# A change to a kernel

A Trainium2 kernel in Tile for eight cores. Each change is traced through the code before it is run; then its result is given, and at the end why.

## The inputs

From the reference program:

~~~python
D_MODEL = 1024
BATCH = 1
SEQ = 512
DEPTH = 1
RET_HEADS = 4
RET_V_DIM = D_MODEL // 2 // RET_HEADS
RET_QK_DIM = RET_V_DIM // 2
RET_CHUNK = 128
ATT_HEAD_DIM = 64
ATT_HEADS = D_MODEL // 2 // ATT_HEAD_DIM
DILATED_CONFIGS = ((128, 1), (512, 4), (2048, 16))
N_EXPERTS = 16
EC_CAPACITY_FACTOR = 2
D_FF_EXPERT = 2048
RET_QK_W = RET_HEADS * RET_QK_DIM
RET_V_W = RET_HEADS * RET_V_DIM
ATT_W = ATT_HEADS * ATT_HEAD_DIM
MIX_WIDTH = RET_V_W + ATT_W
IN_PROJ_WIDTH = 2 * RET_QK_W + 2 * RET_V_W + 3 * ATT_W
RMS_EPS = 1e-6
GN_EPS = 1e-5
MASK_VALUE = -1e30
kernel_name = "hybrid_retention_dilated_attn_ec_moe"
_drawn_inputs = setup_float32
def setup_float32(seed: int = 0) -> dict:
    key = jax.random.key(0)
    ks = jax.random.split(key, 20)
    f32 = jnp.float32
    D, F, E = D_MODEL, D_FF_EXPERT, N_EXPERTS
    nrm = lambda k, shape, s: jax.random.normal(k, shape, f32) * s
    base_logit = jnp.log(2.0 ** (5.0 + jnp.arange(RET_HEADS, dtype=f32)) - 1.0)
    return {
        "x": nrm(ks[0], (BATCH, SEQ, D), 1.0),
        "c": nrm(ks[1], (BATCH, D), 1.0),
        "w_ada": nrm(ks[2], (DEPTH, D, 6 * D), 0.5 * D ** -0.5),
        "b_ada": nrm(ks[3], (DEPTH, 6 * D), 0.01),
        "g_pre_mix": 1.0 + nrm(ks[4], (DEPTH, D), 0.01),
        "g_post_mix": 1.0 + nrm(ks[5], (DEPTH, D), 0.01),
        "g_pre_ffn": 1.0 + nrm(ks[6], (DEPTH, D), 0.01),
        "g_post_ffn": 1.0 + nrm(ks[7], (DEPTH, D), 0.01),
        "w_in": nrm(ks[8], (DEPTH, D, IN_PROJ_WIDTH), D ** -0.5),
        "ret_decay_fwd": base_logit[None] + nrm(ks[9], (DEPTH, RET_HEADS), 0.1),
        "ret_decay_bwd": base_logit[None] + nrm(ks[10], (DEPTH, RET_HEADS), 0.1),
        "w_out": nrm(ks[11], (DEPTH, MIX_WIDTH, D), MIX_WIDTH ** -0.5),
        "w_router": nrm(ks[12], (DEPTH, D, E), D ** -0.5),
        "w_gate_e": nrm(ks[13], (DEPTH, E, D, F), D ** -0.5),
        "w_up_e": nrm(ks[14], (DEPTH, E, D, F), D ** -0.5),
        "w_down_e": nrm(ks[15], (DEPTH, E, F, D), F ** -0.5),
    }
def setup_float32(seed=0):
    import zlib
    import numpy as np
    out = dict(_drawn_inputs(seed))
    spreads = {}
    factors = {'g_pre_mix': 4.082, 'g_post_mix': 3.37, 'g_post_ffn': 8.0}
    for name, (base, spread) in spreads.items():
        noise = np.random.default_rng([zlib.crc32(name.encode()), seed]).standard_normal(out[name].shape)
        drawn = base * np.exp(spread * noise) if base else spread * noise
        out[name] = __import__('jax').numpy.asarray(drawn.astype(out[name].dtype))
    for name, factor in factors.items():
        out[name] = (out[name] * factor).astype(out[name].dtype)
    return out
def setup_inputs():
    return {k: jnp.asarray(v).astype(jnp.bfloat16) for k, v in setup_float32(0).items()}
~~~

## The kernel

This version passes the check below. Parts that the changes do not touch are left out, as marked.

~~~python
import math
import concourse.bass as bass
from concourse import mybir
BF = mybir.dt.bfloat16
F32 = mybir.dt.float32
I32 = mybir.dt.int32
A = mybir.AluOpType
AF = mybir.ActivationFunctionType
AX = mybir.AxisListType
KB = 1024
NW = 7
CHUNKS = ((0, 512), (512, 256), (768, 256))
# ... lines 13 to 22 left out
def kernel(tc, ins, outs):
    nc = tc.nc
    out = outs[0]
    G = [list(range(8))]
    pid_sp = nc.sync.partition_id()
    pid_v = nc.vector.partition_id()
    nsync = mybir.DependencyInfo(mybir.DependencyClass.Sync, mybir.DependencyReason.DATA)
    with (
        tc.sbuf_pool(name="big", bufs=1) as big,
        tc.sbuf_pool(name="per", bufs=1) as per,
        tc.psum_pool(name="ps", bufs=8) as pp,
    ):
        def at(off, shape, dt, name):
            return big.tile(shape, dt, name=name, offset=off)
        def psum(name, dt=F32, n=512):
            return pp.tile([128, n], dt, name=name, tag="ps")
        G0, U0, G1, U1, D = 0, 32 * KB, 64 * KB, 96 * KB, 128 * KB
        o = U1
        vecs = at(o, [128, 128], BF, "vecs"); o += 256
# ... lines 42 to 85 stand in the diff
        moda = per.tile([128, 48], F32, name="moda")
        affa = per.tile([128, 4, 16], F32, name="affa")
        x1f = per.tile([128, 512], F32, name="x1f")
        gvf = per.tile([128, 512], F32, name="gvf")
        selT = per.tile([128, 4, 128], BF, name="selT")
        xeT = per.tile([128, 8, 2, 64], BF, name="xeT")
        hT = per.tile([128, 2, 16, 64], BF, name="hT")
        gat = per.tile([128, 4], F32, name="gat")
        gcol = per.tile([128, 1], F32, name="gcol")
        nc.scalar.dma_start(out=vecs[0:8, :], in_=ins["c"][0].rearrange("(k p) -> k p", p=128))
        for i, nm in enumerate(("g_pre_mix", "g_post_mix", "g_pre_ffn", "g_post_ffn")):
# ... lines 97 to 102 stand in the diff
            nc.sync.dma_start(out=wada[i][:], in_=wa_src[:, :, 256 * i:256 * i + 256])
        wi_src = ins["w_in"][0].rearrange("(k p) n -> p k n", p=128)
        hr = pid_sp // 2
        offs = (1536 + 64 * pid_sp, 64 * hr, 2048 + 64 * pid_sp, 256 + 64 * hr, 2560 + 64 * pid_sp, 512 + 64 * pid_sp,
                1024 + 64 * pid_sp)
        for j, of in enumerate(offs):
            nc.sync.dma_start(out=win[:, :, 64 * j:64 * j + 64], in_=wi_src[:, :, bass.ds(of, 64)])
        for i, nm in enumerate(("ret_decay_fwd", "ret_decay_bwd")):
            nc.sync.dma_start(out=dz[:, i:i + 1], in_=ins[nm][0:1, bass.ds(hr, 1)].to_broadcast([128, 1]))
        wq = []
        def wload(dst, src):
            ins_ = nc.sync.dma_start(out=dst, in_=src)
            if len(wq) >= DEPTH:
                tc.add_manual_dep(ins_.ins, wq[-DEPTH].ins.name, nsync, reason="bounded prefetch depth")
            wq.append(ins_)
        wg = {}
        def load_gu(e, which, base):
            src = ins["w_gate_e" if which == 0 else "w_up_e"][0, e].rearrange("(k p) f -> p k f", p=128)
            for fh in range(2):
                for k in range(8):
# ... lines 123 to 128 stand in the diff
        nc.sync.dma_start(out=wr[:], in_=ins["w_router"][0].rearrange("(k p) n -> p k n", p=128))
        load_gu(0, 1, U0)
        nc.gpsimd.memset(onf[:], 1.0)
# ... lines 132 to 137 stand in the diff
        nslope = per.tile([128, 1], F32, name="nslope")
        nc.vector.tensor_copy(nslope[:], slt[:, bass.ds(pid_v, 1)])
        nc.gpsimd.iota(dS[:], pattern=[[1, 7], [4, 128]], base=-3, channel_multiplier=-4,
                       allow_small_or_imprecise_dtypes=True)
        nc.gpsimd.iota(dI[:], pattern=[[1, 128]], base=512, channel_multiplier=-1)
        slot = per.tile([128, 64], F32, name="slot")
        nc.gpsimd.iota(slot[:], pattern=[[1, 64]], base=0, channel_multiplier=0, allow_small_or_imprecise_dtypes=True)
        nc.scalar.activation(tmp1[:], dS[:], AF.Abs)
        nc.vector.tensor_scalar(tmp2[:], tmp1[:], 64.0, -1e30, A.is_gt, A.mult)
        m0 = m01[:, 0:128]
        m1 = m01[:, 128:256]
        ad3 = tmp1[:, 3, :]
        nc.vector.tensor_single_scalar(dI[:], dI[:], 3, A.bitwise_and)
        nc.vector.tensor_scalar(m0, dI[:], 0.0, None, A.is_equal)
        nc.vector.scalar_tensor_tensor(m0, ad3, 256.0, m0, A.is_le, A.add)
        nc.vector.scalar_tensor_tensor(m0, ad3, 64.0, m0, A.is_le, A.add)
        nc.vector.tensor_scalar(m1, m0, 2.0, math.log(2.0), A.is_ge, A.mult)
        nc.vector.tensor_scalar(tmp2[:, 3, :], m0, 0.0, -1e30, A.is_equal, A.mult)
        nc.vector.tensor_tensor(tmp2[:, 3, :], tmp2[:, 3, :], m1, A.add)
        nc.vector.tensor_scalar(m1, m0, 3.0, math.log(1.5), A.is_ge, A.mult)
# ... lines 158 to 163 left out
        nc.scalar.activation(ze, zn, AF.Exp, scale=-1.0)
        nc.scalar.activation(ze, ze, AF.Ln, bias=1.0)
        nc.vector.scalar_tensor_tensor(lg, z, 0.0, ze, A.min, A.subtract)
        nc.vector.tensor_scalar(nlg, lg, -1.0, None, A.mult)
        nc.vector.tensor_scalar(dst[:], dS[:], 0.0, lg[:, 0:1], A.max, A.mult)
        nc.vector.tensor_scalar(dst2[:], dS[:], 0.0, nlg[:, 1:2], A.min, A.mult)
        nc.vector.tensor_tensor(dst[:], dst[:], dst2[:], A.add)
        nc.scalar.activation(dstr[:], dst[:], AF.Exp)
        pv = psum("pv", BF, 1024)
        nc.tensor.transpose(pv[:, 0:46], vecs[0:46, :], idb[0:46, 0:46])
        nc.vector.tensor_copy(vecT[:], pv[:, 0:46])
        cT = vecT[:, 0:8]
        nc.scalar.activation(cf[:, 0, :], cT, AF.Exp, scale=-1.0)
        nc.vector.tensor_scalar(cf[:, 0, :], cf[:, 0, :], 1.0, None, A.add)
        nc.vector.reciprocal(cf[:, 1, :], cf[:, 0, :])
        nc.vector.tensor_tensor(cf[:, 2, :], cT, cf[:, 1, :], A.mult)
        nc.vector.tensor_copy(csl[:, :, 0], cf[:, 2, :])
# ... lines 181 to 195 stand in the diff
                nc.tensor.transpose(pt[:, 128 * t:128 * t + 128], x[:, t, 128 * k:128 * k + 128], idb[:])
            if k % 2:
                nc.scalar.copy(xT[k][:], pt[:, 0:512])
            else:
                nc.vector.tensor_copy(xT[k][:], pt[:, 0:512])
        pr = psum("pr")
        for t in range(4):
            nc.tensor.matmul(pr[:, 128 * t:128 * t + 128], rst[:, t:t + 1].to_broadcast([128, 128]), idf[:],
                             start=True, stop=True)
        nc.scalar.copy(rbc[:], pr[:])
        pm = psum("pm")
        for ct in range(6):
            for k in range(8):
                nc.tensor.matmul(pm[:, 2 * ct:2 * ct + 2], wada[ct // 2][:, k, 128 * (ct % 2):128 * (ct % 2) + 128],
                                 csl[:, k, :], start=k == 0, stop=k == 7)
        modm = per.tile([128, 6], F32, name="modm")
# ... lines 212 to 238 stand in the diff
                    nc.tensor.matmul(pb[:, 2 * i:2 * i + 2], win[:, k, 128 * i:128 * i + 128], shb[:, k, :],
                                     start=k == 0, stop=k == 7)
            pbv = psum("pbv")
            for k in range(8):
                nc.tensor.matmul(pbv[0:2, 0:192], shb[:, k, :], win[:, k, 256:448], start=k == 0, stop=k == 7)
            bc = per.tile([128, 4], F32, name="bc")
# ... lines 245 to 255 stand in the diff
                nc.scalar.activation(qkh[i][:], qk[i][:], AF.Identity, bias=bqk[:, i:i + 1])
                nc.vector.scalar_tensor_tensor(qkl[i][:], qk[i][:], bqk[:, i:i + 1], qkh[i][:], A.add, A.subtract)
# ... lines 258 to 295 stand in the diff
                ph, pl = pth[t % 2], ptl[t % 2]
# ... lines 297 to 302 stand in the diff
                    for l_, r_ in ((ph, vh), (pl, vh), (ph, vl)):
# ... lines 304 to 437 stand in the diff
                    nc.tensor.matmul(pab[:, 128 * t:128 * t + 128], af2[:, t, e:e + 1].to_broadcast([128, 128]), idf[:],
                                     start=True, stop=True)
                for t in range(4):
# ... lines 441 to 447 stand in the diff
            pxe = [psum("pxe0"), psum("pxe1")]
            for d in range(8):
                for t in range(4):
                    nc.tensor.matmul(pxe[d // 4][:, 128 * (d % 4):128 * (d % 4) + 128], h2a[:, t, 128 * d:128 * d + 128],
                                     sel[:, t, :, :].rearrange("p e s -> p (e s)"), start=t == 0, stop=t == 3)
            xef = xeT[:].rearrange("p d e s -> p (d e s)")
            nc.scalar.copy(xef[:, 0:512], pxe[0][:])
            nc.vector.tensor_copy(xef[:, 512:1024], pxe[1][:])
            pst = psum("pst", BF, 1024)
            pga = psum("pga")
            for t in range(4):
                sl_ = sel[:, t, :, :].rearrange("p e s -> p (e s)")
                nc.tensor.matmul(pga[:, 0:4], sl_, afb[:, t, :], start=t == 0, stop=t == 3)
                nc.tensor.transpose(pst[:, 128 * t:128 * t + 128], sl_, idb[:])
            nc.vector.tensor_copy(selT[:].rearrange("p a b -> p (a b)"), pst[:, 0:512])
            nc.vector.tensor_copy(gat[:], pga[:, 0:4])
            nc.vector.tensor_tensor(gcol[0:64, :], gat[0:64, 0:1], gat[0:64, 2:3], A.add)
            nc.vector.tensor_tensor(gcol[64:128, :], gat[64:128, 1:2], gat[64:128, 3:4], A.add)
        load_gu(1, 0, G1)
# ... lines 467 to 469 left out
        for ci, (c0, cw) in enumerate(CHUNKS):
            nk = 1024 // cw
            for kg in range(16 // nk):
                for e in range(2):
                    t = at(o, [128, nk, cw], BF, f"wd{ci}{kg}{e}"); o += 2 * KB
                    src = ins["w_down_e"][0, e].rearrange("(k p) d -> p k d", p=128)
                    wload(t[:], src[:, nk * kg:nk * kg + nk, c0:c0 + cw])
                    for i in range(nk):
                        wd[e, ci, nk * kg + i] = t[:, i, :]
        assert o <= 192 * KB
        for e in range(2):
            for fh in range(2):
                pg_ = psum("pgt")
                pu_ = psum("pup")
# ... lines 484 to 486 left out
                            nc.tensor.matmul(dstp[:, 64 * f:64 * f + 64], wg[e, which, k, fh][:, 128 * f:128 * f + 128],
                                             xeT[:, k, e, :], start=k == 0, stop=k == 7)
                sl_ = per.tile([128, 512], BF, name="sil")
                nc.scalar.activation(sl_[:], pg_[:], AF.Silu)
                nc.vector.tensor_tensor(hT[:, e, 8 * fh:8 * fh + 8, :].rearrange("p a b -> p (a b)"), sl_[:], pu_[:],
                                        A.mult)
        o = G0
        ye = at(o, [128, 1024], BF, "ye"); o += 2 * KB
        par = [at(o + 4 * 2 * c0, [128, 4, cw], BF, f"par{ci}") for ci, (c0, cw) in enumerate(CHUNKS)]; o += 8 * KB
        moe = at(o, [128, 8, 512], BF, "moe"); o += 8 * KB
# ... lines 497 to 509 stand in the diff
                    for e in range(2):
                        nc.tensor.matmul(pd[64 * e:64 * e + 64, 0:cw], hT[:, e, k, :], wd[e, ci, k],
                                         start=k == 0, stop=k == 15)
                nc.scalar.activation(ye[:, c0:c0 + cw], pd[:, 0:cw], AF.Identity, scale=gcol[:])
                for t in range(4):
                    pc = psum("pc")
                    nc.tensor.matmul(pc[:, 0:cw], selT[:, t, :], ye[:, c0:c0 + cw], start=True, stop=True)
                    if t % 2:
                        nc.scalar.copy(par[ci][:, t, :], pc[:, 0:cw])
                    else:
                        nc.vector.tensor_copy(par[ci][:, t, :], pc[:, 0:cw])
                hp = slice(0, 64) if ci == 0 else slice(64, 128)
                hc = slice(0, 512) if ci == 0 else slice(256 * (ci - 1), 256 * ci)
                inc = cc.remote_dma_broadcast_einops(moe[hp, :, hc], par[ci][:], remote_sem=cc.sems[ci],
                                                     rearrange="R (S a) t c -> S (a t) R c", sizes={"S": 8})
                cc.wait_inc(cc.sems[ci], inc, acquire=[moe[hp, :, hc]])
                pr_ = psum("pr_")
# ... lines 527 to 539 stand in the diff
        for dh in range(2):
# ... lines 541 to 545 stand in the diff
~~~

## The check

Each version is built for the chip and then run in the instruction-level simulator with its race detector on. The run must end, and the outputs must be finite and agree with the reference within bounds. A version can fail by a data race, a semaphore race, a deadlock, NaN or inf, wrong values, a read of memory that it has not written, or a refusal by the build. The simulator fills memory that was never written with NaN and refuses most reads of bytes that still belong to an earlier tile. Tile gives a tile its slot at its first write; tiles of one tag take their slots in the order in which the code first writes them, while other ready work may be reordered; a deadlock over slots is found when the kernel is built. The race detector takes semaphore waits and drains, with what follows from them, as order. Queue order serves between TensorE's matmuls and transposes, except in the row-tile case below; on another engine it does not order a compute instruction's write after an earlier compute instruction's read, whatever the distance. It also counts as data races, when nothing orders them, two engines on one PSUM bank and 32-partition quadrant, reads included; two matmuls from different row tiles of one tiling mode into one bank and quadrant; and two Pool instructions in which different Q7 cores both read or both write the same 16 partitions, the cores being counted from each operand's start partition. A wait on an engine's compute instruction covers its earlier compute instructions. Most reads of SBUF or PSUM bytes last written under another tensor's name are refused, padding included.

## Change 1, to the kernel above

~~~diff
--- before.py
+++ after.py
@@ -42,44 +42,72 @@
         vecT = at(o, [128, 46], F32, "vecT"); o += 192
         csl = at(o, [128, 8, 2], BF, "csl"); o += 32
         cf = at(o, [128, 4, 8], F32, "cf"); o += 128
-        wada = [at(o + 4096 * i, [128, 8, 256], BF, f"wada{i}") for i in range(3)]; o += 12 * KB
-        ox = o
-        x = at(o, [128, 4, 1024], BF, "x"); o += 8 * KB
+        wada = [at(o + 4096 * i, [128, 8, 256], BF, f"wada{i}") for i in range(3)]
+        sbs = [at(o + 2 * KB * i, [128, 512], F32, f"sbs{i}") for i in range(4)]
+        rbs = [at(o + 8 * KB + 2 * KB * i, [128, 512], F32, f"rbs{i}") for i in range(2)]; o += 12 * KB
+        x = at(o, [128, 4, 1024], BF, "x")
+        vf = at(o, [128, 4, 192], F32, "vf")
+        vh = at(o + 3 * KB, [128, 4, 128], BF, "vh")
+        vl = at(o + 4 * KB, [128, 4, 128], BF, "vl")
+        sg = at(o + 5 * KB, [128, 4, 64], F32, "sg")
+        bvb = at(o + 6 * KB, [128, 192], F32, "bvb")
+        brow = at(o + 6912, [2, 192], F32, "brow"); o += 8 * KB
         win = at(o, [128, 8, NW * 64], BF, "win"); o += 7 * KB
         dS = at(o, [128, 7, 128], F32, "dS"); o += 3584
         assert o <= 128 * KB
         o = G1
-        whi = [at(o + 896 * k, [128, 448], BF, f"whi{k}") for k in range(8)]; o += 7 * KB
-        wlo = [at(o + 896 * k, [128, 448], BF, f"wlo{k}") for k in range(8)]; o += 7 * KB
+        whq = [at(o + 512 * k, [128, 256], BF, f"whq{k}") for k in range(8)]; o += 4 * KB
+        wlq = [at(o + 512 * k, [128, 256], BF, f"wlq{k}") for k in range(8)]; o += 4 * KB
+        whv = [at(o + 384 * k, [128, 192], BF, f"whv{k}") for k in range(8)]; o += 3 * KB
+        wlv = [at(o + 384 * k, [128, 192], BF, f"wlv{k}") for k in range(8)]; o += 3 * KB
         xT = [at(o + 1024 * k, [128, 512], BF, f"xT{k}") for k in range(8)]; o += 8 * KB
         rbc = at(o, [128, 512], F32, "rbc"); o += 2 * KB
-        bstr = at(o, [128, 7, 128], F32, "bstr"); o += 3584
-        dstr = at(o, [128, 7, 128], F32, "dstr"); o += 3584
         assert o <= 96 * KB
         o = D
         wout = at(o, [128, 8, 1024], BF, "wout"); o += 16 * KB
-        qk = [at(o + 2 * KB * i, [128, 512], F32, f"qk{i}") for i in range(2)]; o += 4 * KB
+        qk = [at(o + 2 * KB * i, [128, 512], F32, f"qk{i}") for i in range(2)]
+        rth = [at(o + KB * i, [128, 512], BF, f"rth{i}") for i in range(4)]; o += 4 * KB
         qkh = [at(o + KB * i, [128, 512], BF, f"qkh{i}") for i in range(2)]; o += 2 * KB
         qkl = [at(o + KB * i, [128, 512], BF, f"qkl{i}") for i in range(2)]; o += 2 * KB
-        vf = at(ox, [128, 4, 192], F32, "vf")
-        vh = at(ox + 3 * KB, [128, 4, 128], BF, "vh")
-        vl = at(ox + 4 * KB, [128, 4, 128], BF, "vl")
-        ry = at(o, [128, 4, 192], F32, "ry"); o += 3 * KB
-        tmp1 = at(o, [128, 7, 128], F32, "tmp1")
-        tmp2 = at(o + 3584, [128, 7, 128], F32, "tmp2")
-        sbs = [at(o + 2 * KB * i, [128, 512], F32, f"sbs{i}") for i in range(4)]; o += 8 * KB
+        ry1 = at(o, [128, 4, 128], F32, "ry1"); o += 2 * KB
+        ry2 = at(o, [128, 4, 64], F32, "ry2"); o += KB
+        yr1 = at(o, [64, 8, 128], F32, "yr1"); o += 4 * KB
+        yr2 = at(o, [64, 8, 64], F32, "yr2"); o += 2 * KB
+        oh = o
         pth = [at(o + KB * i, [128, 4, 128], BF, f"pth{i}") for i in range(2)]; o += 2 * KB
         ptl = [at(o + KB * i, [128, 4, 128], BF, f"ptl{i}") for i in range(2)]; o += 2 * KB
-        dst = at(o, [128, 7, 128], F32, "dst_a")
-        dst2 = at(o + 3584, [128, 7, 128], F32, "dst_b")
-        dI = at(o + 7168, [128, 128], I32, "dI")
-        m01 = at(o - 2 * KB, [128, 256], F32, "m01")
-        rth = [at(o + KB * i, [128, 512], BF, f"rth{i}") for i in range(4)]; o += 4 * KB
         rtl = [at(o + KB * i, [128, 512], BF, f"rtl{i}") for i in range(4)]; o += 4 * KB
-        assert o <= 192 * KB - 14 * KB, o
-        o = 192 * KB - 14 * KB
-        yr = at(o, [64, 8, 192], F32, "yr"); o += 6 * KB
-        h2a = at(o, [128, 4, 1024], BF, "h2a"); o += 8 * KB
+        h2a = at(oh, [128, 4, 1024], BF, "h2a")
+        ob = o
+        bstr = at(o, [128, 7, 128], F32, "bstr"); o += 3584
+        dstr = at(o, [128, 7, 128], F32, "dstr"); o += 3584
+        orow_ = o
+        grow = [at(o + 2 * KB * i, [128, 512], F32, f"grow{i}") for i in range(3)]
+        xrow = at(o + 6 * KB, [128, 512], BF, "xrow")
+        xoT = at(o + 7 * KB, [128, 8, 64], BF, "xoT")
+        yn = at(o + 8 * KB, [64, 8, 64], F32, "yn")
+        yTh = at(o + 10 * KB, [128, 8, 64], BF, "yTh")
+        yTl = at(o + 11 * KB, [128, 8, 64], BF, "yTl")
+        wx = at(o + 12 * KB, [128, 8, 16], F32, "wx")
+        wxl = at(o + 12 * KB + 512, [128, 2, 8, 16], BF, "wxl")
+        prm = at(o + 13 * KB, [128, 128], F32, "prm")
+        assert o + 14 * KB <= 192 * KB
+        oc = D + 20 * KB
+        tmp1 = at(oc, [128, 7, 128], F32, "tmp1")
+        tmp2 = at(oc + 3584, [128, 7, 128], F32, "tmp2")
+        dst = at(oc + 7 * KB, [128, 7, 128], F32, "dst_a")
+        dst2 = at(oc + 7 * KB + 3584, [128, 7, 128], F32, "dst_b")
+        dI = at(oc + 14 * KB, [128, 128], I32, "dI")
+        m01 = at(oc + 14 * KB + 512, [128, 256], F32, "m01")
+        assert oc + 16 * KB <= oh + 3 * KB
+        mg = at(D + 16 * KB, [128, 512], F32, "mg")
+        mgT = at(D + 18 * KB, [128, 8, 64], F32, "mgT")
+        junk = at(D + 20 * KB, [128, 512], BF, "junk")
+        h2r = at(D + 21 * KB, [128, 512], BF, "h2r")
+        h2t = at(D + 22 * KB, [128, 512], F32, "h2t")
+        thr = at(ob, [128, 7, 128], F32, "thr")
+        scr = at(ob + 4 * KB, [128, 512], BF, "scr")
+        sel = at(ob + 5 * KB, [128, 4, 2, 64], BF, "sel")
         idb = per.tile([128, 128], BF, name="idb")
         idf = per.tile([128, 128], F32, name="idf")
         onf = per.tile([128, 128], F32, name="onf")
@@ -97,6 +125,7 @@
             nc.scalar.dma_start(out=vecs[8 + 8 * i:16 + 8 * i, :], in_=ins[nm][0].rearrange("(k p) -> k p", p=128))
         nc.scalar.dma_start(out=vecs[40:46, :], in_=ins["b_ada"][0].rearrange("(k p) -> k p", p=128))
         dz = per.tile([128, 2], BF, name="dz")
+        nc.scalar.preload_act_table_set("natural_log_exp_and_others")
         nc.sync.dma_start(out=x[:], in_=ins["x"][0].rearrange("(p t) d -> p t d", t=4))
         wa_src = ins["w_ada"][0].rearrange("(k p) n -> p k n", p=128)
         for i in range(3):
@@ -123,6 +152,9 @@
                     t = at(base + 2 * KB * (fh * 8 + k), [128, 1024], BF, f"w{e}{which}{k}{fh}")
                     wload(t[:], src[:, k, 1024 * fh:1024 * fh + 1024])
                     wg[e, which, k, fh] = t
+        for dh in range(2):
+            nc.sync.dma_start(out=xrow[64 * dh:64 * dh + 64, :],
+                              in_=ins["x"][0, bass.ds(pid_sp * 64, 64), 512 * dh:512 * dh + 512])
         load_gu(0, 0, G0)
         nc.sync.dma_start(out=wout[:], in_=ins["w_out"][0].rearrange("(k p) n -> p k n", p=128))
         wr = per.tile([128, 8, 16], BF, name="wr")
@@ -132,6 +164,8 @@
         nc.gpsimd.affine_select(out=idf[:], in_=onf[:], pattern=[[-1, 128]], base=0, channel_multiplier=1,
                                 compare_op=A.is_equal, fill=0.0)
         nc.vector.tensor_copy(idb[:], idf[:])
+        nc.vector.tensor_tensor(prm[:, 0:64], idf[:, 0:64], idf[:, 64:128], A.add)
+        nc.vector.tensor_copy(prm[:, 64:128], prm[:, 0:64])
         slt = per.tile([128, 8], F32, name="slt")
         for i in range(8):
             nc.gpsimd.memset(slt[:, i:i + 1], -(2.0 ** -(i + 1)))
@@ -181,15 +215,17 @@
         nc.vector.tensor_tensor(csl[:, :, 1], cf[:, 2, :], csl[:, :, 0], A.subtract)
         gpm, gqm, gpf, gqf = (vecT[:, 8 + 8 * i:16 + 8 * i] for i in range(4))
         ss = per.tile([128, 4], F32, name="ss")
+        rst = per.tile([128, 4], F32, name="rst")
         for t in range(4):
-            nc.scalar.activation(at_scr(at, t, D), x[:, t, :], AF.Square,
-                                 accum_out=ss[:, t:t + 1])
-        rst = per.tile([128, 4], F32, name="rst")
+            nc.scalar.activation(at(G1 + 2 * KB * (t % 2), [128, 1024], BF, f"sqs{t}")[:], x[:, t, :], AF.Square,
+                                 scale=1.0 / 32, accum_out=ss[:, t:t + 1])
         eps = per.tile([128, 2], F32, name="eps")
         nc.gpsimd.memset(eps[:, 0:1], 1e-6)
         nc.gpsimd.memset(eps[:, 1:2], 1e-5)
-        nc.scalar.activation(ss[:], ss[:], AF.Ln, scale=1.0 / 1024, bias=eps[:, 0:1])
-        nc.scalar.activation(rst[:], ss[:], AF.Exp, scale=-0.5)
+        def rsqrt(dst_, src, b_):
+            nc.scalar.activation(dst_, src, AF.Ln, bias=b_)
+            nc.scalar.activation(dst_, dst_, AF.Exp, scale=-0.5)
+        rsqrt(rst[:], ss[:], eps[:, 0:1])
         for k in range(8):
             pt = psum("pt", BF, 1024)
             for t in range(4):
@@ -212,27 +248,29 @@
         pmv = pm[:, 0:12].rearrange("p (c h) -> p c h", h=2)
         nc.vector.tensor_tensor(modm[:], pmv[:, :, 0], vecT[:, 40:46], A.add)
         nc.vector.tensor_tensor(modm[:], pmv[:, :, 1], modm[:], A.add)
-        with tc.collective(replica_groups=G, shared_outs=[moda[:], yr[:], affa[:], h2a[:]], sems=4) as cc:
+        with tc.collective(replica_groups=G, shared_outs=[moda[:], yr1[:], yr2[:]], sems=3) as cc:
             inc = cc.remote_dma_broadcast_einops(moda[:].rearrange("p (r c) -> p r c", r=8), modm[:],
                                                  remote_sem=cc.sems[0], repeat="R p c -> S p R c")
             cc.wait_inc(cc.sems[0], inc, acquire=[moda[:]])
             sec = [moda[:, 8 * i:8 * i + 8] for i in range(6)]
             shm, scm, gam, shf, scf, gaf = sec
             sv = per.tile([128, 6, 8], F32, name="sv")
-            s1, gv1, s2, gv2, shm_l = (sv[:, i, :] for i in range(5))
+            s1, gv1, s2, gv2 = (sv[:, i, :] for i in range(4))
             nc.vector.scalar_tensor_tensor(s1, scm, 1.0, gpm, A.add, A.mult)
             shb = per.tile([128, 8, 2], BF, name="shb")
             nc.vector.tensor_copy(shb[:, :, 0], shm)
             nc.vector.tensor_tensor(shb[:, :, 1], shm, shb[:, :, 0], A.subtract)
-            for k in range(8):
-                nc.scalar.activation(whi[k][:], win[:, k, :], AF.Identity, scale=s1[:, k:k + 1])
-                nc.vector.scalar_tensor_tensor(wlo[k][:], win[:, k, :], s1[:, k:k + 1], whi[k][:], A.mult, A.subtract)
+            for wh_, wl_, a, b in ((whq, wlq, 0, 256), (whv, wlv, 256, 448)):
+                for k in range(8):
+                    nc.scalar.activation(wh_[k][:], win[:, k, a:b], AF.Identity, scale=s1[:, k:k + 1])
+                    nc.vector.scalar_tensor_tensor(wl_[k][:], win[:, k, a:b], s1[:, k:k + 1], wh_[k][:], A.mult,
+                                                   A.subtract)
             pa = [psum("pa"), psum("pb")]
             for k in range(8):
                 for i in range(2):
-                    nc.tensor.matmul(pa[i][:], whi[k][:, 128 * i:128 * i + 128], xT[k][:], start=k == 0, stop=False)
+                    nc.tensor.matmul(pa[i][:], whq[k][:, 128 * i:128 * i + 128], xT[k][:], start=k == 0, stop=False)
                 for i in range(2):
-                    nc.tensor.matmul(pa[i][:], wlo[k][:, 128 * i:128 * i + 128], xT[k][:], start=False, stop=k == 7)
+                    nc.tensor.matmul(pa[i][:], wlq[k][:, 128 * i:128 * i + 128], xT[k][:], start=False, stop=k == 7)
             pb = psum("pbias")
             for i in range(2):
                 for k in range(8):
@@ -245,11 +283,9 @@
             bqk = bc[:, 2:4]
             nc.vector.tensor_copy(bc[:, 0:2], pb[:, 0:4].rearrange("p (i h) -> p i h", h=2)[:, :, 1])
             nc.vector.tensor_tensor(bqk, pb[:, 0:4].rearrange("p (i h) -> p i h", h=2)[:, :, 0], bc[:, 0:2], A.add)
-            brow = at(ox + 6912, [2, 192], F32, "brow")
             nc.scalar.copy(brow[:], pbv[0:2, 0:192])
             pbb = psum("pbb")
             nc.tensor.matmul(pbb[:, 0:192], onf[0:2, :], brow[:], start=True, stop=True)
-            bvb = at(ox + 6 * KB, [128, 192], F32, "bvb")
             nc.scalar.copy(bvb[:], pbb[:, 0:192])
             for i in range(2):
                 nc.vector.tensor_tensor(qk[i][:], pa[i][:], rbc[:], A.mult)
@@ -258,38 +294,53 @@
             for t in range(4):
                 pvv = psum("pvv")
                 for k in range(8):
-                    for w in (whi, wlo):
-                        nc.tensor.matmul(pvv[:, 0:192], xT[k][:, 128 * t:128 * t + 128], w[k][:, 256:448],
-                                         start=k == 0 and w is whi, stop=k == 7 and w is wlo)
+                    for w in (whv, wlv):
+                        nc.tensor.matmul(pvv[:, 0:192], xT[k][:, 128 * t:128 * t + 128], w[k][:],
+                                         start=k == 0 and w is whv, stop=k == 7 and w is wlv)
                 nc.vector.scalar_tensor_tensor(vf[:, t, :], pvv[:, 0:192], rst[:, t:t + 1], bvb[:], A.mult, A.add)
             nc.scalar.copy(vh[:], vf[:, :, 0:128])
             nc.gpsimd.tensor_tensor(vl[:], vf[:, :, 0:128], vh[:], A.subtract)
-            sg = at(ox + 5 * KB, [128, 4, 64], F32, "sg")
             nc.scalar.activation(sg[:], vf[:, :, 128:192], AF.Exp, scale=-1.0)
-            nc.gpsimd.tensor_scalar(sg[:], sg[:], 1.0, 1.0, A.add, A.mult)
+            nc.gpsimd.tensor_scalar(sg[:], sg[:], 1.0, None, A.add)
             nc.vector.reciprocal(sg[:], sg[:])
-            nc.gpsimd.tensor_tensor(ry[:, :, 128:192], vf[:, :, 128:192], sg[:], A.mult)
+            nc.gpsimd.tensor_tensor(ry1[:, :, 64:128], vf[:, :, 128:192], sg[:], A.mult)
             def three(ps_, l0, l1, r0, r1):
                 nc.tensor.matmul(ps_, l0, r0, start=True, stop=False)
                 nc.tensor.matmul(ps_, l1, r0, start=False, stop=False)
                 nc.tensor.matmul(ps_, l0, r1, start=False, stop=True)
+            for t in range(4):
+                c0, c1 = 128 * t, 128 * t + 128
+                prt = psum("prt")
+                three(prt[:], qkh[1][64:128, c0:c1], qkl[1][64:128, c0:c1], qkh[0][64:128, :], qkl[0][64:128, :])
+                dstrip = dstr[:, 3 - t:7 - t, :].rearrange("p a b -> p (a b)")
+                rb = rbs[t % 2]
+                nc.vector.scalar_tensor_tensor(rb[:], prt[:], 0.125, dstrip, A.mult, A.mult)
+                nc.scalar.copy(rth[t][:], rb[:])
+                nc.gpsimd.tensor_tensor(rtl[t][:], rb[:], rth[t][:], A.subtract)
             am = per.tile([128, 4, 4], F32, name="am")
             for t in range(4):
                 c0, c1 = 128 * t, 128 * t + 128
                 psc = psum("psc")
                 three(psc[:], qkh[0][0:64, c0:c1], qkl[0][0:64, c0:c1], qkh[1][0:64, :], qkl[1][0:64, :])
-                prt = psum("prt")
-                three(prt[:], qkh[1][64:128, c0:c1], qkl[1][64:128, c0:c1], qkh[0][64:128, :], qkl[0][64:128, :])
-                sb = sbs[t % 2]
+                sb = sbs[t]
                 strip = bstr[:, 3 - t:7 - t, :].rearrange("p a b -> p (a b)")
-                dstrip = dstr[:, 3 - t:7 - t, :].rearrange("p a b -> p (a b)")
                 nc.vector.scalar_tensor_tensor(sb[:], psc[:], 0.125, strip, A.mult, A.add)
                 nc.vector.tensor_reduce(am[:, t, 0:1], sb[:], axis=AX.X, op=A.max, negate=True)
                 nc.scalar.activation(sb[:], sb[:], AF.Exp, bias=am[:, t, 0:1], accum_out=am[:, t, 1:2])
-                rb = sbs[2 + t % 2]
-                nc.vector.scalar_tensor_tensor(rb[:], prt[:], 0.125, dstrip, A.mult, A.mult)
-                nc.scalar.copy(rth[t][:], rb[:])
-                nc.gpsimd.tensor_tensor(rtl[t][:], rb[:], rth[t][:], A.subtract)
+            for t in range(4):
+                py = psum("pyr")
+                n = 0
+                for j in range(4):
+                    for l_, r_ in ((rth, vh), (rtl, vh), (rth, vl)):
+                        nc.tensor.matmul(py[:, 0:64], l_[j][:, 128 * t:128 * t + 128], r_[:, j, 64:128],
+                                         start=n == 0, stop=n == 11)
+                        n += 1
+                nc.scalar.copy(ry1[:, t, 0:64], py[:, 0:64])
+            inc = cc.remote_dma_broadcast_einops(yr1[:], ry1[:], remote_sem=cc.sems[1],
+                                                 rearrange="R (S a) t c -> S (a t) R c", sizes={"S": 8})
+            cc.wait_inc(cc.sems[1], inc, acquire=[yr1[:]])
+            for t in range(4):
+                sb = sbs[t]
                 ppt = psum("ppt")
                 for j in range(4):
                     nc.tensor.transpose(ppt[:, 128 * j:128 * j + 128], sb[:, 128 * j:128 * j + 128], idf[:])
@@ -297,6 +348,8 @@
                 phf, plf = (q[:].rearrange("p a b -> p (a b)") for q in (ph, pl))
                 nc.scalar.copy(phf, ppt[:])
                 nc.vector.tensor_tensor(plf, ppt[:], phf, A.subtract)
+            for t in range(4):
+                ph, pl = pth[t % 2], ptl[t % 2]
                 py = psum("py")
                 n = 0
                 for j in range(4):
@@ -304,134 +357,119 @@
                         nc.tensor.matmul(py[:, 0:64], l_[:, j, :], r_[:, j, 0:64], start=n == 0, stop=n == 11)
                         n += 1
                 nc.vector.reciprocal(am[:, t, 2:3], am[:, t, 1:2])
-                nc.vector.tensor_scalar(ry[:, t, 0:64], py[:, 0:64], am[:, t, 2:3], None, A.mult)
-            for t in range(4):
-                py = psum("pyr")
-                n = 0
-                for j in range(4):
-                    for l_, r_ in ((rth, vh), (rtl, vh), (rth, vl)):
-                        nc.tensor.matmul(py[:, 0:64], l_[j][:, 128 * t:128 * t + 128], r_[:, j, 64:128],
-                                         start=n == 0, stop=n == 11)
-                        n += 1
-                nc.scalar.copy(ry[:, t, 64:128], py[:, 0:64])
-            inc = cc.remote_dma_broadcast_einops(yr[:], ry[:], remote_sem=cc.sems[1],
+                nc.vector.tensor_scalar(ry2[:, t, :], py[:, 0:64], am[:, t, 2:3], None, A.mult)
+            inc = cc.remote_dma_broadcast_einops(yr2[:], ry2[:], remote_sem=cc.sems[2],
                                                  rearrange="R (S a) t c -> S (a t) R c", sizes={"S": 8})
-            cc.wait_inc(cc.sems[1], inc, acquire=[yr[:]])
+            cc.wait_inc(cc.sems[2], inc, acquire=[yr2[:]])
             nc.gpsimd.tensor_tensor(gv1, gam, gqm, A.mult)
             nc.vector.scalar_tensor_tensor(s2, scf, 1.0, gpf, A.add, A.mult)
             nc.gpsimd.tensor_tensor(gv2, gaf, gqf, A.mult)
-            o = D + 16 * KB
-            xo = at(o, [128, 8, 64], F32, "xo"); o += 2 * KB
-            for k in range(8):
-                nc.vector.tensor_copy(xo[:, k, :].rearrange("p (a t) -> p t a", t=4),
-                                      xT[k][:].rearrange("p (t q) -> p t q", t=4)[:, :, bass.ds(pid_v * 16, 16)])
-            gvb = at(o, [128, 4, 2, 64], F32, "gvb"); o += 2 * KB
-            for i in range(2):
-                nc.vector.tensor_copy(gvb[:, :, i, :], gv2[:, 4 * i:4 * i + 4].unsqueeze(2).to_broadcast([128, 4, 64]))
-            pg = psum("pg")
-            for i in range(4):
-                nc.tensor.transpose(pg[:, 128 * i:128 * i + 128], gvb[:, i, :, :].rearrange("p a b -> p (a b)"), idf[:])
-            nc.scalar.copy(gvf[:], pg[:])
-            yn = at(o, [64, 8, 64], F32, "yn"); o += 2 * KB
-            yTh = at(o, [128, 8, 64], BF, "yTh"); o += KB
-            yTl = at(o, [128, 8, 64], BF, "yTl"); o += KB
-            mg = at(o, [128, 8, 64], F32, "mg"); o += 2 * KB
-            sq = at(o, [128, 8, 64], F32, "sq"); o += 2 * KB
-            x1T = at(o, [128, 8, 64], F32, "x1T"); o += 2 * KB
-            h2 = at(o, [128, 8, 64], F32, "h2"); o += 2 * KB
-            h2h = at(o, [128, 8, 64], BF, "h2h"); o += KB
-            h2l = at(o, [128, 8, 64], BF, "h2l"); o += KB
-            rr = at(o, [128, 2, 64], F32, "rr"); o += KB
-            h2r = at(o, [64, 1024], BF, "h2r"); o += 2 * KB
-            assert o <= D + 50 * KB
+            def mkrow(vec, dst_):
+                pg = psum("pg")
+                for i in range(4):
+                    for h in range(2):
+                        nc.tensor.matmul(pg[64 * h:64 * h + 64, 128 * i:128 * i + 128],
+                                         vec[:, 4 * h + i:4 * h + i + 1].to_broadcast([128, 64]), idf[:],
+                                         start=True, stop=True)
+                nc.scalar.copy(dst_, pg[:])
+            mkrow(gv1, grow[0][:])
+            b16 = lambda v: v.unsqueeze(2).to_broadcast([128, 8, 16])
+            nc.gpsimd.tensor_tensor(wx[:], wr[:], b16(s2), A.mult)
+            nc.gpsimd.tensor_copy(wxl[:, 0], wx[:])
+            nc.gpsimd.tensor_tensor(wxl[:, 1], wx[:], wxl[:, 0], A.subtract)
+            shfb = per.tile([128, 8, 2], BF, name="shfb")
+            nc.gpsimd.tensor_copy(shfb[:, :, 0], shf)
+            nc.gpsimd.tensor_tensor(shfb[:, :, 1], shf, shfb[:, :, 0], A.subtract)
+            pxo = psum("pxo", BF, 1024)
+            for d in range(8):
+                hs = slice(64 * (d // 4), 64 * (d // 4) + 64)
+                nc.tensor.transpose(pxo[:, 64 * d:64 * d + 64], xrow[hs, 128 * (d % 4):128 * (d % 4) + 128], idb[hs, hs])
+            nc.scalar.copy(xoT[:].rearrange("p a b -> p (a b)"), pxo[:, 0:512])
+            plx = psum("plx")
+            for h in range(2):
+                for k in range(8):
+                    nc.tensor.matmul(plx[0:64, 0:16], xoT[:, k, :], wxl[:, h, k, :], start=k + h == 0, stop=k + h == 8)
+            for h in range(2):
+                for k in range(8):
+                    nc.tensor.matmul(plx[0:64, 16:32], shfb[:, k, h:h + 1].to_broadcast([128, 64]), wr[:, k, :],
+                                     start=k + h == 0, stop=k + h == 8)
+            lx = per.tile([64, 32], F32, name="lx")
+            nc.scalar.copy(lx[:], plx[0:64, 0:32])
+            mkrow(s2, grow[1][:])
+            mkrow(shf, grow[2][:])
+            mkrow(gv2, gvf[:])
+            f2 = lambda t_: t_.rearrange("p a b -> p (a b)")
             bs = per.tile([64, 4, 6], F32, name="bs")
             mv = per.tile([64, 4, 2], F32, name="mv")
+            nc.scalar.copy(yn[:], yr1[:, :, 0:64])
             for h in range(4):
-                nc.vector.tensor_copy(yn[:, 2 * h:2 * h + 2, :], yr[:, 2 * h:2 * h + 2, 64:128])
-                nc.vector.bn_stats(bs[:, h, :], yn[:, 2 * h:2 * h + 2, :].rearrange("p a b -> p (a b)"))
+                nc.vector.bn_stats(bs[:, h, :], f2(yn[:, 2 * h:2 * h + 2, :]))
                 nc.vector.bn_aggr(mv[:, h, :], bs[:, h, :])
             gr = per.tile([64, 4], F32, name="gr")
-            nc.scalar.activation(gr[:], mv[:, :, 1], AF.Ln, bias=eps[0:64, 1:2])
-            nc.scalar.activation(gr[:], gr[:], AF.Exp, scale=-0.5)
+            rsqrt(gr[:], mv[:, :, 1], eps[0:64, 1:2])
             for h in range(4):
                 v_ = yn[:, 2 * h:2 * h + 2, :]
                 nc.vector.tensor_scalar(v_, v_, mv[:, h, 0:1], gr[:, h:h + 1], A.subtract, A.mult)
-            nc.vector.tensor_tensor(yn[:], yn[:], yr[:, :, 128:192], A.mult)
-            pty = psum("pty")
-            ya = at(D + 46 * KB, [64, 512], F32, "ya")
-            nc.scalar.copy(ya[:].rearrange("p (a b) -> p a b", a=8), yr[:, :, 0:64])
-            for j in range(4):
-                nc.tensor.transpose(pty[:, 256 + 64 * j:256 + 64 * j + 64], ya[:, 128 * j:128 * j + 128], idf[0:64, 0:64])
-            for j in range(4):
-                nc.tensor.transpose(pty[:, 64 * j:64 * j + 64], yn[:, 2 * j:2 * j + 2, :].rearrange("p a b -> p (a b)"), idf[0:64, 0:64])
-            f2 = lambda t_: t_[:].rearrange("p a b -> p (a b)")
-            nc.scalar.copy(f2(yTh), pty[:])
-            nc.vector.tensor_tensor(f2(yTl), pty[:], f2(yTh), A.subtract)
+            nc.vector.tensor_tensor(yn[:], yn[:], yr1[:, :, 64:128], A.mult)
             pmx = psum("pmx")
-            for d in range(8):
-                for k in range(8):
-                    for r_ in (yTh, yTl):
-                        nc.tensor.matmul(pmx[:, 64 * d:64 * d + 64], wout[:, k, 128 * d:128 * d + 128], r_[:, k, :],
-                                         start=k == 0 and r_ is yTh, stop=k == 7 and r_ is yTl)
-            def rms_bc(src, dst, i):
-                nc.scalar.activation(f2(sq), src, AF.Square)
+            for hf, src_ in ((0, f2(yn[:])), (1, f2(yr2[:]))):
+                pty = psum("pty")
+                for j in range(4):
+                    nc.tensor.transpose(pty[:, 64 * j:64 * j + 64], src_[:, 128 * j:128 * j + 128], idf[0:64, 0:64])
+                th = f2(yTh[:, 4 * hf:4 * hf + 4, :])
+                nc.scalar.copy(th, pty[:, 0:256])
+                nc.vector.tensor_tensor(f2(yTl[:, 4 * hf:4 * hf + 4, :]), pty[:, 0:256], th, A.subtract)
+                for r_ in (yTh, yTl):
+                    for k in range(4 * hf, 4 * hf + 4):
+                        for dh in range(2):
+                            nc.tensor.matmul(pmx[64 * dh:64 * dh + 64, :], r_[:, k, :],
+                                             wout[:, k, 512 * dh:512 * dh + 512],
+                                             start=k == 0 and r_ is yTh, stop=k == 7 and r_ is yTl)
+        with tc.collective(replica_groups=G, shared_outs=[affa[:], h2a[:]], sems=3) as cc:
+            st = per.tile([128, 4], F32, name="st")
+            def rms(src, i, dst_):
+                nc.scalar.activation(junk[:], src, AF.Square, scale=1.0 / 32, accum_out=st[:, i:i + 1])
                 pq = psum("pq")
-                for d in range(8):
-                    nc.tensor.matmul(pq[:, 0:64], onf[:], sq[:, d, :], start=d == 0, stop=d == 7)
-                nc.scalar.activation(dst, pq[:, 0:64], AF.Ln, scale=1.0 / 1024, bias=eps[:, 0:1])
-                nc.scalar.activation(dst, dst, AF.Exp, scale=-0.5)
-            rms_bc(pmx[:], rr[:, 0, :], 0)
-            b3 = lambda v: v.unsqueeze(2).to_broadcast([128, 8, 64])
-            t3 = lambda v: v.unsqueeze(1).to_broadcast([128, 8, 64])
-            nc.vector.tensor_tensor(mg[:], pmx[:].rearrange("p (a b) -> p a b", a=8), b3(gv1), A.mult)
-            nc.vector.tensor_tensor(mg[:], mg[:], t3(rr[:, 0, :]), A.mult)
-            nc.vector.tensor_tensor(x1T[:], mg[:], xo[:], A.add)
-            rms_bc(f2(x1T), rr[:, 1, :], 1)
-            nc.vector.tensor_tensor(mg[:], x1T[:], b3(s2), A.mult)
-            nc.vector.tensor_tensor(mg[:], mg[:], t3(rr[:, 1, :]), A.mult)
-            nc.vector.tensor_tensor(h2[:], mg[:], b3(shf), A.add)
-            nc.scalar.copy(h2h[:], h2[:])
-            nc.vector.tensor_tensor(h2l[:], h2[:], h2h[:], A.subtract)
+                nc.tensor.matmul(pq[:, 0:1], prm[:], st[:, i:i + 1], start=True, stop=True)
+                rsqrt(dst_, pq[:, 0:1], eps[:, 0:1])
+            nc.vector.tensor_tensor(mg[:], pmx[:], grow[0][:], A.mult)
+            rms(pmx[:], 0, st[:, 2:3])
+            nc.vector.scalar_tensor_tensor(x1f[:], mg[:], st[:, 2:3], xrow[:], A.mult, A.add)
+            rms(x1f[:], 1, st[:, 3:4])
+            pmt = [psum("pmt0"), psum("pmt1")]
+            for dh in range(2):
+                hs = slice(64 * dh, 64 * dh + 64)
+                for i in range(4):
+                    nc.tensor.transpose(pmt[dh][:, 64 * i:64 * i + 64], mg[hs, 128 * i:128 * i + 128], idf[hs, hs])
+                eng = nc.vector.tensor_copy if dh else nc.scalar.copy
+                eng(f2(mgT[:, 4 * dh:4 * dh + 4, :]), pmt[dh][:, 0:256])
             pl_ = psum("plg")
-            n = 0
             for k in range(8):
-                for l_ in (h2h, h2l):
-                    nc.tensor.matmul(pl_[0:64, 0:16], l_[:, k, :], wr[:, k, :], start=n == 0, stop=n == 15)
-                    n += 1
+                nc.tensor.matmul(pl_[0:64, 0:16], mgT[:, k, :], wx[:, k, :], start=k == 0, stop=k == 7)
             ra = per.tile([64, 16], F32, name="ra")
             rm = per.tile([64, 4], F32, name="rm")
-            nc.vector.tensor_reduce(rm[:, 0:1], pl_[0:64, 0:16], axis=AX.X, op=A.max, negate=True)
-            nc.scalar.activation(ra[:], pl_[0:64, 0:16], AF.Exp, bias=rm[:, 0:1], accum_out=rm[:, 1:2])
+            nc.vector.scalar_tensor_tensor(ra[:], pl_[0:64, 0:16], st[0:64, 2:3], lx[:, 0:16], A.mult, A.add)
+            nc.vector.scalar_tensor_tensor(ra[:], ra[:], st[0:64, 3:4], lx[:, 16:32], A.mult, A.add)
+            nc.vector.tensor_reduce(rm[:, 0:1], ra[:], axis=AX.X, op=A.max, negate=True)
+            nc.scalar.activation(ra[:], ra[:], AF.Exp, bias=rm[:, 0:1], accum_out=rm[:, 1:2])
             nc.vector.reciprocal(rm[:, 2:3], rm[:, 1:2])
             nc.vector.tensor_scalar(ra[:], ra[:], rm[:, 2:3], None, A.mult)
-            inc = cc.remote_dma_broadcast_einops(affa[:], ra[:], remote_sem=cc.sems[2],
+            inc = cc.remote_dma_broadcast_einops(affa[:], ra[:], remote_sem=cc.sems[0],
                                                  repeat="R (a t) e -> S (R a) t e", sizes={"t": 4})
-            cc.wait_inc(cc.sems[2], inc, acquire=[affa[:]])
-            ph2 = psum("ph2", BF, 1024)
-            for d in range(8):
-                nc.tensor.transpose(ph2[0:64, 128 * d:128 * d + 128], h2h[:, d, :], idb[:])
-            nc.scalar.copy(h2r[:, 0:512], ph2[0:64, 0:512])
-            nc.vector.tensor_copy(h2r[:, 512:1024], ph2[0:64, 512:1024])
-            inc = cc.remote_dma_broadcast_einops(h2a[:], h2r[:], remote_sem=cc.sems[3],
-                                                 repeat="R (a t) d -> S (R a) t d", sizes={"t": 4})
-            cc.wait_inc(cc.sems[3], inc, acquire=[h2a[:]])
-            px1 = psum("px1")
-            x1P = at(D + 48 * KB, [128, 4, 2, 64], F32, "x1P")
-            for i in range(2):
-                nc.gpsimd.tensor_copy(x1P[:, :, i, :], x1T[:, 4 * i:4 * i + 4, :])
-            for i in range(4):
-                nc.tensor.transpose(px1[:, 128 * i:128 * i + 128], x1P[:, i, :, :].rearrange("p a b -> p (a b)"), idf[:])
-            nc.scalar.copy(x1f[:], px1[:])
-            o2 = D + 46 * KB
-            thr = at(D + 36 * KB, [128, 7, 128], F32, "thr")
+            cc.wait_inc(cc.sems[0], inc, acquire=[affa[:]])
+            nc.vector.scalar_tensor_tensor(h2t[:], x1f[:], st[:, 3:4], grow[1][:], A.mult, A.mult)
+            nc.vector.tensor_tensor(h2r[:], h2t[:], grow[2][:], A.add)
+            for dh in range(2):
+                h2d = h2a[:, :, 512 * dh:512 * dh + 512]
+                inc = cc.remote_dma_broadcast_einops(h2d, h2r[64 * dh:64 * dh + 64, :], remote_sem=cc.sems[1 + dh],
+                                                     repeat="R (a t) d -> S (R a) t d", sizes={"t": 4})
+                cc.wait_inc(cc.sems[1 + dh], inc, acquire=[h2d])
             nc.gpsimd.iota(thr[:], pattern=[[1, 7], [4, 128]], base=-3, channel_multiplier=-4,
                            allow_small_or_imprecise_dtypes=True)
             nc.vector.tensor_scalar(thr[:], thr[:], 0.0, -1e-38, A.is_lt, A.mult)
             af2 = per.tile([128, 4, 2], F32, name="af2")
             nc.vector.tensor_copy(af2[:], affa[:, :, bass.ds(pid_v * 2, 2)])
             rk = per.tile([128, 4, 2], F32, name="rk")
-            scr = at(D + 40 * KB, [128, 512], F32, "scr")
-            sel = at(D + 42 * KB, [128, 4, 2, 64], BF, "sel")
             for e in range(2):
                 pab = psum("pab")
                 for t in range(4):
@@ -441,7 +479,7 @@
                     nc.vector.scalar_tensor_tensor(scr[:], pab[:], af2[:, t, e:e + 1],
                                                    thr[:, 3 - t:7 - t, :].rearrange("p a b -> p (a b)"),
                                                    A.subtract, A.is_gt, accum_out=rk[:, t, e:e + 1])
-                    nc.vector.tensor_scalar(sel[:, t, e, :], slot[:], rk[:, t, e:e + 1], None, A.is_equal)
+                    nc.gpsimd.tensor_scalar(sel[:, t, e, :], slot[:], rk[:, t, e:e + 1], None, A.is_equal)
             afb = per.tile([128, 4, 4], BF, name="afb")
             nc.vector.tensor_copy(afb[:, :, 0:2], af2[:])
             nc.vector.tensor_tensor(afb[:, :, 2:4], af2[:], afb[:, :, 0:2], A.subtract)
@@ -497,13 +535,12 @@
         oall = at(o, [128, 8, 512], BF, "oall"); o += 8 * KB
         m2 = at(o, [128, 512], F32, "m2"); o += 2 * KB
         orow = at(o, [128, 512], BF, "orow"); o += KB
-        prm = at(o, [128, 128], F32, "prm"); o += 512
+        prm = at(o, [128, 128], F32, "prm2"); o += 512
+        nc.vector.tensor_tensor(prm[:, 0:64], idf[:, 0:64], idf[:, 64:128], A.add)
+        nc.vector.tensor_copy(prm[:, 64:128], prm[:, 0:64])
         with tc.collective(replica_groups=G, shared_outs=[moe[:], oall[:]], sems=4) as cc:
             ssq = per.tile([128, 4], F32, name="ssq")
             nc.vector.memset(ssq[:], 0.0)
-            nc.vector.tensor_copy(prm[:, 0:64], idf[:, 0:64])
-            nc.vector.tensor_tensor(prm[:, 0:64], prm[:, 0:64], idf[:, 64:128], A.add)
-            nc.vector.tensor_copy(prm[:, 64:128], prm[:, 0:64])
             for ci, (c0, cw) in enumerate(CHUNKS):
                 pd = psum("pd")
                 for k in range(16):
@@ -527,13 +564,12 @@
                 for r in range(8):
                     nc.tensor.matmul(pr_[hp, 0:cw], idb[hp, hp], moe[hp, r, hc], start=r == 0, stop=r == 7)
                 nc.vector.tensor_tensor(m2[hp, hc], pr_[hp, 0:cw], gvf[hp, hc], A.mult)
-                nc.scalar.activation(sl_[hp, hc], pr_[hp, 0:cw], AF.Square, accum_out=ssq[hp, ci:ci + 1])
+                nc.scalar.activation(sl_[hp, hc], pr_[hp, 0:cw], AF.Square, scale=1.0 / 32, accum_out=ssq[hp, ci:ci + 1])
             nc.vector.tensor_reduce(ssq[:, 3:4], ssq[:, 0:3], axis=AX.X, op=A.add)
             pf = psum("pf")
             nc.tensor.matmul(pf[:, 0:1], prm[:], ssq[:, 3:4], start=True, stop=True)
             fr = per.tile([128, 2], F32, name="fr")
-            nc.scalar.activation(fr[:, 0:1], pf[:, 0:1], AF.Ln, scale=1.0 / 1024, bias=eps[:, 0:1])
-            nc.scalar.activation(fr[:, 1:2], fr[:, 0:1], AF.Exp, scale=-0.5)
+            rsqrt(fr[:, 1:2], pf[:, 0:1], eps[:, 0:1])
             nc.vector.scalar_tensor_tensor(orow[:], m2[:], fr[:, 1:2], x1f[:], A.mult, A.add)
             inc = cc.remote_dma_broadcast_einops(oall[:], orow[:], remote_sem=cc.sems[3], repeat="R p c -> S p R c")
             cc.wait_inc(cc.sems[3], inc, acquire=[oall[:]])
@@ -541,5 +577,3 @@
             eng = nc.sync if dh == 0 else nc.scalar
             eng.dma_start(out=out[0].rearrange("(r l) d -> l r d", l=64)[:, :, 512 * dh:512 * dh + 512],
                           in_=oall[64 * dh:64 * dh + 64, :, :])
-def at_scr(at, t, base):
-    return at(base + 16 * KB + 2 * KB * (t % 2), [128, 1024], BF, f"sqs{t}")[:]
~~~

### Trace

1. The diff, in order.
- Layout: `wada` now shares bytes with `sbs` (8 KiB) and `rbs` (4 KiB). `x` shares with `vf`, `vh`, `vl`, `sg`, `bvb`, `brow`. `whi/wlo` become `whq/wlq/whv/wlv`. `rth` shares with `qk`. `ry`, `yr` split into `ry1/ry2`, `yr1/yr2`. `h2a` lies over `pth/ptl/rtl`. Setup scratch moves to `oc`. New: `grow`, `xrow`, `xoT`, `prm`, `wx`, `wxl`, `mgT`, `junk`, `h2t`.
- Startup: a table preload, two `xrow` DMAs, `prm`; Square scaled by 1/32; helper `rsqrt`.
- First collective: outputs `moda`, `yr1`, `yr2`, sems 0 to 2. Projection weights are split. The retention score loop comes first, then the attention score loop and the `pyr` loop, then the `yr1` broadcast, then attention's transposes and `py` in separate loops over `t`, then `yr2`.
- Router and norm setup: `mkrow`, banks `pg`, `pxo`, `plx`; `pty` and `pmx` reworked into rows.
- Second collective: `affa`, `h2a`, sems 0 to 2; banks `pq`, `pmt0`, `pmt1`, `plg`.
- Selection: `scr` in bf16, `sel` written on Pool. Tail: `prm2`, scaled Square, `rsqrt`, `at_scr` removed.

2. Space. U1: the prefix is 256+192+32+128 = 608 bytes; with 12288+8192+7168+3584 it makes 31840, below 32768. G1: 4+4+3+3+8+2 = 24 KiB of 32. D: `wout` 16, `rth` 20, `qkh/qkl` 24, `ry1` 26, `ry2` 27, `yr1` 31, `yr2` 33 = `oh`, `pth/ptl` 37, `rtl` 41 = `ob`, `bstr/dstr` 48, then 14 more = 62 KiB of 64. `oc + 16 KB` is D+36 KiB and `oh + 3 KB` is D+36 KiB, so that assert holds with equality. `brow` ends at 6912+768 = 7680 of 8192. All asserts close.

3. Does an alias read another tile's bytes? `rth[t]` is written by `nc.scalar.copy(rth[t][:], rb[:])` after the last `qk` read, and `pyr` reads `rth`. `mg` covers `rth[0:2]` only after `pyr`. `sbs` is written by the scale-and-add from `psc` after the last `wada` read in `pm`. `thr` (ob to +3.5 KiB), `scr` (+4 to +5) and `sel` (+5 to +6) come after the last strip read. `xrow` at D+54 KiB has no earlier owner. Each is written under its own name first.

4. Retention, `t`=0, 1, 3: `rbs[0]`, `rbs[1]`, `rbs[1]`. Each `rb` is consumed by the copy and the Pool subtract of its own trip, so two buffers suffice. Scores use `sbs[t]`, four separate buffers, kept for the later transposes. The `pyr` group writes `ry1[:, t, 0:64]`, and the gate fills 64:128. With R=8, a=16, t=4, c=128, the broadcast fits `yr1` [64, 8, 128].

5. Attention after the split. The first loop now ends after `nc.vector.tensor_tensor(plf, ppt[:], phf, A.subtract)`; a new `for t in range(4):` holds the `py` matmuls. Are four generations of `ph` alive? `pth = [... for i in range(2)]` has two.
- Producer trip 0 writes `pth[0]`, trip 1 `pth[1]`, trip 2 overwrites `pth[0]`, trip 3 overwrites `pth[1]`.
- Consumer trip 0 reads `pth[0]`, which holds block 2; trip 1 reads block 3; trips 2 and 3 read their own.
- Then `ry2[:, 0, :]` is block 2's numerator times block 0's reciprocal `am[:, 0, 2:3]`.

Tile orders these accesses faithfully, so this is no race: it is finite, wrong attention output for half the tokens. It reaches `yr2`, `pmx`, the router and the output. This is a value fault, certain on every schedule. Whether something stops the run earlier remains to be seen.

6. `mkrow`: the stationary operand has 128 rows and 64 columns, and outputs go to `pg[0:64]` and `pg[64:128]`. These are column tiles with the full row extent, in different quadrants for different `h`. The value is vec[n] of feature 512h+128i+n, matching the row layout. Closed.

7. `pxo = psum("pxo", BF, 1024)` is one 2 KiB bank. The loop takes `hs = slice(64 * (d // 4), 64 * (d // 4) + 64)` and issues `nc.tensor.transpose(pxo[:, 64 * d:64 * d + 64], xrow[hs, ...], idb[hs, hs])`.
- d=0: contraction partitions 0-63, row tile 0, output all 128 partitions, columns 0-63.
- d=3: row tile 0, columns 192-255.
- d=4: partitions 64-127, row tile 64, output all 128 partitions, columns 256-319, same bank.
- d=7: row tile 64, columns 448-511.

Does anything order d=3 before d=4? Both are on TensorE, and each depends only on the `xrow` DMAs, `idb` and the bank's slot, all of which precede the loop. The first reader, `nc.scalar.copy(xoT...)`, comes after d=7. No wait by another engine stands between them. The Trainium skill's PSUM page states that different row tiles may not access one bank at the same time, that software must synchronise them, and that such writes into one bank and quadrant raise the collision. Disjoint columns do not help, since the rule is by bank and quadrant. Queue order between TensorE instructions stops at row tiles, and Tile adds only queue order there. All four quadrants are shared. This is a PSUM data race.

8. Is a transpose exempt from that? The Trainium skill's TensorE page calls it a MATMUL with transpose mode on, with the data as an operand, so it occupies row groups as a matmul does. It is not exempt. The similar `mg` transposes with `idf[hs, hs]` go to `pmt[dh]`, a bank per half, so those are clean.

9. Other row-tile users. `psc` uses rows 0-63 and `prt` rows 64-127, in separate psum tiles. `pr_[hp, ...]` with `idb[hp, hp]` writes quadrants 0-1 from row tile 0 and 2-3 from row tile 64, so they do not share a quadrant. `pty` takes sources on partitions 0-63 only. `pmx` uses full rows and two column tiles.

10. `plx`: `start=k + h == 0` holds only at the first trip and `stop=k + h == 8` only at h=1, k=7. The second group's start clears bits after the first group has ended, and data stays. `pmx` starts at k=0 with `yTh` for each `dh` and stops at k=7 with `yTl`; the groups lie in different quadrants.

11. Operands. Pool touches `wx`, `wxl`, `shfb`, `sel`, `slot`, `rk`: all SBUF, all starting at partition 0. The router matmuls pair bf16 with bf16 (`xoT`, `wxl`) and fp32 with fp32 (`mgT`, `wx`). `pxo` is bf16 like `xrow`. `prm` is called inside `rms` before its name is rebound to `prm2`.

12. Slots and semaphores. Eight PSUM slots: `pmx` is freed by `mg` and the first `rms`; `pmt` and `pq` are read at once. Each collective uses each of sems 0, 1, 2 once. The half-row `h2a` sends use sems 1 and 2. No cycle shows.

13. Weighing. Two faults are certain: stale `pth/ptl` for blocks 0 and 1 (step 5), and the two row tiles of `pxo` in one bank (step 7). The first shows only when outputs are compared at the end; the second is met by the race detector while the kernel runs. The forecast is a data race at the `pxo` transposes, with wrong values behind it.

Verdict before the run: it fails with a data race (chance of passing: 3 in 100).

### Result

The version failed with a data race.

~~~text
concourse.bass_interp.WorkerRaceCondition: Worker process crashed during simulation: 1 (exit code 1), 2 (exit code 1), 3 (exit code 1), 4 (exit code 1), 5 (exit code 1), 6 (exit code 1), 7 (exit code 1), 8 (exit code 1)
Worker 1 raised bass_rust.PsumBankConflict: PSUM bank conflict (core 0): PE WRITE(pxo_913) and the earlier PE WRITE(pxo_913) both use PSUM bank 7, partitions 0-31, and nothing orders them: the earlier instruction is PE instruction #679 and engine PE is only synchronized with PE instructions through #567. PSUM collision: two Tensor Engine matmuls from different row tiles (stationary operands at SBUF partitions 0 and 64, tiling mode 64x128) write the same PSUM bank quadrant (partitions 0-127 and 0-127) without ordering. The PE array runs different row tiles of one tiling mode concurrently; on tr [cut]
Prior Instruction I-917 :  PE Matmult out=[dt.bfloat16@pxo_913_set+192:[[1024, 128], [1, 64]]] in=[dt.bfloat16@idb_221_set:[[128, 64], [1, 64]], dt.bfloat16@xrow_199_set+384:[[512, 64], [1, 128]]] start_tensor_calc=True stop_tensor_calc=True is_transpose=True tile_size=(64, 128) tile_position=(0, 0) ldweights=False  layer=timed_kernel
Current Instruction I-918 :  PE Matmult out=[dt.bfloat16@pxo_913_set+256:[[1024, 128], [1, 64]]] in=[dt.bfloat16@idb_221_set+8256:[[128, 64], [1, 64]], dt.bfloat16@xrow_199_set+32768:[[512, 64], [1, 128]]] start_tensor_calc=True stop_tensor_calc=True is_transpose=True tile_size=(64, 128) tile_position=(64, 0) ldweights=False  layer=timed_kernel
Prior Instruction Traceback:
File "kernel.py", line 386, in kernel
nc.tensor.transpose(pxo[:, 64 * d:64 * d + 64], xrow[hs, 128 * (d % 4):128 * (d % 4) + 128], idb[hs, hs])
~~~

## Trying a fix

Step 7 found this fault: I-917 at `pxo_913_set+192` is d=3, row tile 0, and I-918 at `+256` is d=4, row tile 64. A repair gives each row tile its own bank. Step 5's stale `pth`/`ptl` needs one loop again.

~~~diff
--- before.py
+++ after.py
@@ -349,6 +349,4 @@
                 nc.scalar.copy(phf, ppt[:])
                 nc.vector.tensor_tensor(plf, ppt[:], phf, A.subtract)
-            for t in range(4):
-                ph, pl = pth[t % 2], ptl[t % 2]
                 py = psum("py")
                 n = 0
@@ -381,9 +379,11 @@
             nc.gpsimd.tensor_copy(shfb[:, :, 0], shf)
             nc.gpsimd.tensor_tensor(shfb[:, :, 1], shf, shfb[:, :, 0], A.subtract)
-            pxo = psum("pxo", BF, 1024)
+            pxo = [psum("pxo0", BF, 1024), psum("pxo1", BF, 1024)]
             for d in range(8):
                 hs = slice(64 * (d // 4), 64 * (d // 4) + 64)
-                nc.tensor.transpose(pxo[:, 64 * d:64 * d + 64], xrow[hs, 128 * (d % 4):128 * (d % 4) + 128], idb[hs, hs])
-            nc.scalar.copy(xoT[:].rearrange("p a b -> p (a b)"), pxo[:, 0:512])
+                nc.tensor.transpose(pxo[d // 4][:, 64 * (d % 4):64 * (d % 4) + 64],
+                                    xrow[hs, 128 * (d % 4):128 * (d % 4) + 128], idb[hs, hs])
+            for dh in range(2):
+                nc.scalar.copy(xoT[:, 4 * dh:4 * dh + 4, :].rearrange("p a b -> p (a b)"), pxo[dh][:, 0:256])
             plx = psum("plx")
             for h in range(2):
~~~

Each half of `xrow` now writes its own bank, as `pmt` does, and two copies of 256 columns fill the 512 of `xoT`. With `py` back in the producer's trip, every `pth`/`ptl` pair is read before its reuse two trips later. One more PSUM tile is short-lived among eight slots, and SBUF is unchanged. The remaining risk is a fault past instruction 679, in the reworked router, norms or second collective, none of which has run yet. Chance of passing: 80 in 100.

The patched version passed the check.

The pass bears out both edits together; neither was tested alone, and the patched version was not run on a chip. The patch cures both faults and adds no wait; it gives up the separate consumer loop of attention. The forecast says of the router and norms "none of which has run yet", but `mkrow(gv1, grow[0][:])` and the writes of `wx` stand before `pxo` in the code, so part may have run.

## Why change 1 failed

The deciding rule is in the message and on the Trainium skill's PSUM page: different row tiles of one tiling mode must not write one bank and quadrant unordered, and queue order does not serve there. Before the change no such pair arose here, since `xo` was copied from `xT`, whose transposes use all 128 partitions.

For `pth` and `ptl` the rule is that two buffers hold only the last two blocks; before the change each trip's `py` read its own pair.

A chip would likely be harmed: the PSUM page reports error 1004 or silently wrong sums for such matmul writes. This transpose pair was not run there.

The trace in hindsight. The forecast was right. Step 7 decided it, placing the fault at the switch from `d`=3 to `d`=4. Step 8's question whether a transpose is exempt is settled: the message calls it a Matmult with `is_transpose=True`.

Step 5's stale `pth` was never put to the comparison of outputs, since the race ended the run first, yet it follows from two buffers for four blocks.

Step 3's alias closures and step 12's "No cycle shows" are supported by the patched version's pass, in the simulator only.

To carry over. When a change transposes or multiplies operands from both partition halves into one PSUM tile, check each stationary operand's start partition: different row tiles of one tiling mode must not write one bank and quadrant unordered, even for disjoint columns; separate banks, a wait or an explicit drain cures it. When it splits a loop into a producer and a consumer, count the buffers against the trips.
